# A change to a kernel

A Trainium2 kernel in raw Bass. Each change is traced through the code before it is run; then its result is given, and at the end why.

## The inputs

From the reference program:

~~~python
D_MODEL = 2048
BATCH = 1
SEQ = 512
DEPTH = 1
DEC_BATCH = 8
DEC_SEQ = 1
PAST_LEN = 256
PAGE_SIZE = 128
H_ATT = 8
DK_ATT = 64
DV_ATT = 128
H_RNN = 8
DK_RNN = 128
DV_RNN = 128
D_ATT = H_ATT * DV_ATT
D_RNN = H_RNN * DV_RNN
D_MIX = D_ATT + D_RNN
QK_ATT_W = H_ATT * 2 * DK_ATT
RNN_K_W = H_RNN * DK_RNN
IN_WIDTHS = (QK_ATT_W, QK_ATT_W, D_ATT, RNN_K_W, RNN_K_W, D_RNN, D_RNN)
D_IN = QK_ATT_W * 2 + D_ATT + RNN_K_W * 2 + D_RNN * 2
D_FF = 5632
CONV_W = 3
D_PLE = 256
ROPE_THETA = 10000.0
EPS = 1e-6
Q_BLOCK = 128
RNN_CHUNK = 16
NEG_INF = -1e30
kernel_name = "hymba_diffattn_hgrn2_convffn_step"
~~~

The reference program's inputs, by name, type and shape:

~~~text
x_prompt: float32 [1, 512, 2048]
x_sample: float32 [8, 1, 2048]
p_prompt: float32 [1, 1, 512, 256]
p_sample: float32 [1, 8, 1, 256]
cache_k: float32 [1, 20, 128, 8, 128]
cache_v: float32 [1, 20, 128, 8, 128]
state_rnn: float32 [1, 8, 8, 128, 128]
state_ffn_conv: float32 [1, 8, 2, 5632]
page_table: int32 [8, 2]
norm_mix: float32 [1, 2048]
w_in: float32 [1, 2048, 7168]
q_norm: float32 [1, 64]
k_norm: float32 [1, 64]
lam_q1: float32 [1, 64]
lam_k1: float32 [1, 64]
lam_q2: float32 [1, 64]
lam_k2: float32 [1, 64]
att_out_norm: float32 [1, 128]
rnn_out_norm: float32 [1, 128]
lower_bounds: float32 [2, 1024]
w_out: float32 [1, 2048, 2048]
norm_ffn: float32 [1, 2048]
w_gate: float32 [1, 2048, 5632]
w_up: float32 [1, 2048, 5632]
conv_w: float32 [1, 3, 5632]
conv_b: float32 [1, 5632]
w_down: float32 [1, 5632, 2048]
norm_ple: float32 [1, 2048]
w_ple_gate: float32 [1, 2048, 2048]
w_ple_proj: float32 [1, 256, 2048]
~~~

## The kernel

This version passes the check below. Parts that the changes do not touch are left out, as marked.

~~~python
from contextlib import ExitStack
import numpy as np
import concourse.bass as bass
from concourse import mybir
F32 = mybir.dt.float32
F32R = mybir.dt.float32r
I32 = mybir.dt.int32
ALU = mybir.AluOpType
ACT = mybir.ActivationFunctionType
AX = mybir.AxisListType
P = 128
D = 2048
SEQ = 512
NS = 8
T = SEQ + NS
TH = T // 2
KT = D // P
HEADS = 8
DK = 64
PAGE = 128
PAGES = 2
NPG = NS * PAGES
PAST = PAGE * PAGES
D_FF = 5632
FB = D_FF // P
GROUPS = 4
GF = FB // GROUPS
PLE = 256
CHUNK = 16
NCH = SEQ // CHUNK
CPB = P // CHUNK
EPS = 1e-6
LAM_INIT = 0.8 - 0.6
FINITE = 3e38
SCALE = DK ** -0.5
KC = 8
DOWN_TILES = (6, 5)
GATE_TILES = 6
BLOCK_AT = {"q": 0, "k": 1024, "v": 2048, "f": 4096, "i": 5120, "r": 3072, "g": 6144}
BLOCKS = list(BLOCK_AT)
HEAD_CHUNKS = 2 * len(BLOCKS)
OUT_CHUNKS = 2 * KT
FF_CHUNKS = 4 * GF
DOWN_CHUNKS = 2 * KT
GROUP_CHUNKS = FF_CHUNKS + DOWN_CHUNKS
PLE_CHUNKS = 3 * KT
C_OUT = HEADS * HEAD_CHUNKS
C_RNN = C_OUT + KT
C_FFN = C_OUT + OUT_CHUNKS
C_PLE = C_FFN + GROUPS * GROUP_CHUNKS
C_END = C_PLE + PLE_CHUNKS
ATTENTION = {
    5: ["ssq_q"], 7: ["rot_q"], 9: ["ssq_k"],
    13: ["rot_k", "pages0"], 14: ["pages1", "v_nat"], 15: ["k_nat", "score0"],
    16: ["s_score"], 17: ["score1"], 18: ["w0"], 19: ["s_prob", "score2", "w1"],
    21: ["score3"], 22: ["w2"], 24: ["w3", "s_out"], 25: ["s_turn", "att_out"], 27: ["ssq_a"],
}
RECURRENCE = {
    3: ["i_nat"], 5: ["kh_nat", "intra"], 6: ["upd0"], 8: ["upd1", "rnn0"], 10: ["upd2", "rnn1"],
    12: ["upd3", "rnn2"], 15: ["rnn3"], 16: ["s_upd"], 18: ["s_rnn"], 20: ["ssq_r"],
}
HALVES = 2 * HEAD_CHUNKS
K_PAGES_AT = {True: {10: range(NPG)}, False: {6: range(0, 6), 8: range(6, 11), 10: range(11, NPG)}}
V_PAGES_AT = {18: range(0, 6), 20: range(6, 11), 22: range(11, NPG)}
def tasks_of(attention, recurrence):
    plan = []
    for s in range(HALVES):
        plan.append((RECURRENCE.get(s, []) if recurrence else []) + (ATTENTION.get(s, []) if attention else []))
    return plan
def late_parts(plan, s):
    late = ["late_" + name for name in plan[s - 1] if name.startswith("score")] if s > 0 else []
    return (["late_ssq_r"] if s > 1 and "ssq_r" in plan[s - 2] else []) + late
class Scratch:
    def __init__(self):
        self.base = [0, 0]
    def place(self, names):
        names = list(names) + (["pad"] if len(names) % 2 else [])
        self.at = {n: (i % 2, i // 2) for i, n in enumerate(names)}
        self.per = len(names) // 2
        self.start = list(self.base)
        self.padded = names[-1] == "pad"
    def close(self, times):
        self.base = [b + times * self.per for b in self.start]
    def last(self, it):
        return 1, it * self.per + self.start[1]
    def place_ffn(self):
        self.at = {"c_old": (0, 0), "c_new": (1, 0)}
        self.per = 1
        self.start = list(self.base)
        self.padded = False
    def close_ffn(self):
        self.base = [self.start[0] + GROUPS, self.start[1] + FB]
    def task(self, name, it=0):
        b, i = self.at[name]
        return b, it * self.per + (self.start[b] + i + 1)
ROWS_A = {"norm_mix": 0, "norm_ffn": 16, "norm_ple": 32, "lb0": 48, "lb1": 56, "q": 64, "k": 65, "att": 66, "rnn": 67}
NROWS_A = 68
COL_CW = [NROWS_A, NROWS_A + FB, NROWS_A + 2 * FB, NROWS_A + 3 * FB]
NCOLS = NROWS_A + 4 * FB
FF_STEPS = 4
EARLY_CHUNKS = 4
POOL_TILES = 8
SUM_EARLY = KT - POOL_TILES
EARLY_SPLITS = {KC - 1: 1, KC + 4: 2}
_K = {}
_n = 0
for _name, _w in (("ident", P), ("ones", P), ("eps", 1),
                  ("swap", P), ("ones64", P), ("cos", T), ("sin", T),
                  ("causal", SEQ), ("restart", SEQ), ("chunk_pairs", P), ("chunk_of", CPB),
                  ("pad_q", NS * 16), ("delta8", NS * NS), ("delta_p", NS), ("pairs", NS),
                  ("coef", 2), ("maps", 2)):
    _K[_name] = (_n, _w)
    _n += _w
NCONST = _n
NKEPT = _K["swap"][0]
def constants():
    c = np.zeros((P, NCONST), np.float32)
    def put(name, a):
        at, w = _K[name]
        c[: a.shape[0], at:at + w] = a
    p = np.arange(P)
    put("ident", np.eye(P, dtype=np.float32))
    swap = np.zeros((P, P), np.float32)
    for d in range(P):
        if d % DK < DK // 2:
            swap[d + DK // 2, d] = -1.0
        else:
            swap[d - DK // 2, d] = 1.0
    put("swap", swap)
    put("ones64", (p[:, None] // DK == p[None, :] // DK).astype(np.float32))
    put("ones", np.ones((P, P), np.float32))
    half = DK // 2
    inv = (np.float32(1.0) / np.power(np.float32(10000.0), np.arange(half, dtype=np.float32) * np.float32(2.0 / DK))).astype(np.float32)
    pos = np.concatenate([np.arange(SEQ), np.full(NS, PAST)]).astype(np.float32)
    ang = (inv[p % half][:, None] * pos[None, :]).astype(np.float32)
    put("cos", np.cos(ang).astype(np.float32))
    put("sin", np.sin(ang).astype(np.float32))
    causal = np.zeros((P, SEQ), np.float32)
    causal[:, SEQ - P:] = np.where(p[None, :] <= p[:, None], 0.0, -1e30)
    put("causal", causal)
    put("restart", np.tile((np.arange(SEQ) % CHUNK != 0).astype(np.float32), (P, 1)))
    same = p[:, None] // CHUNK == p[None, :] // CHUNK
    put("chunk_pairs", (same & (p[:, None] <= p[None, :])).astype(np.float32))
    put("chunk_of", (p[:, None] // CHUNK == np.arange(CPB)[None, :]).astype(np.float32))
    pad = np.zeros((P, NS, NS, 2), np.float32)
    for b in range(NS):
        for m in range(2):
            pad[m * DK:(m + 1) * DK, b, b, m] = 1.0
    put("pad_q", pad.reshape(P, -1))
    put("delta8", np.tile(np.eye(NS, dtype=np.float32).reshape(1, -1), (P, 1)))
    put("delta_p", np.eye(NS, dtype=np.float32))
    put("pairs", (np.arange(16)[:, None] // 2 == np.arange(NS)[None, :]).astype(np.float32))
    put("coef", np.stack([np.arange(16) % 2 == 0, -(np.arange(16) % 2.0)], 1).astype(np.float32))
    put("eps", np.full((P, 1), EPS, np.float32))
    put("maps", np.stack([p < DK, p >= DK], 1).astype(np.float32))
    return c
def program(nc, a, o):
    ctx = ExitStack()
    early, heads, late = ExitStack(), ExitStack(), ExitStack()
    def sem(name):
        return ctx.enter_context(nc.semaphore(name))
    def sb(name, shape, dt=F32, into=ctx):
        return into.enter_context(nc.sbuf_tensor(name, shape, dt))
    mix_d = nc.dram_tensor("mix_scratch", [KT, P, T], F32, kind="Internal").ap()
    xt_d = nc.dram_tensor("x_scratch", [KT, P, T], F32, kind="Internal").ap()
    const = sb("const", [P, NKEPT])
    vecs = sb("vecs", [P, NCOLS])
    act_hi = sb("act_hi", [P, KT, T], F32R)
    act_lo = sb("act_lo", [P, KT, T], F32R)
    w_raw = sb("w_raw", [P, 2, KC, P])
    w_hi = sb("w_hi", [P, 2, KC, P], F32R)
    w_lo = sb("w_lo", [P, 2, KC, P], F32R)
    R = sb("R", [P, T])
    sq_sum = sb("sq_sum", [P, T])
    sqx = sb("sqx", [P, 2, T])
    pad_out = sb("pad_out", [32, 1])
    def K(name):
        at, w = _K[name]
        return const[:, at:at + w] if at < NKEPT else tables[:, at - NKEPT:at - NKEPT + w]
    def vec(row, n=1):
        return vecs[:, row:row + n]
    ident = K("ident")
    x_nat = sb("x_nat", [P, 4, D], into=early)
    xs_nat = sb("xs_nat", [NS, D], into=early)
    xT0 = sb("xT0", [P, KT, T], into=early)
    sq_pool = sb("sq_pool", [P, T], into=early)
    rows_a = sb("rows_a", [P, P], into=early)
    rows_b = sb("rows_b", [P, 2, P], into=early)
    early.close()
    def hb(name, shape, dt=F32):
        return sb(name, shape, dt, heads)
    kT = hb("kT", [P, NS, PAST + 1])
    q_map = hb("q_map", [P, 2, SEQ])
    score = hb("score", [P, 2, SEQ])
    wgt = hb("wgt", [P, SEQ])
    wT = hb("wT", [P, 10, P])
    k_pages = hb("k_pages", [P, NPG, P])
    k_nat = hb("k_nat", [P, 5, P])
    v_nat = hb("v_nat", [P, 5, P])
    coef = hb("coef", [16, 1])
    lb = hb("lb", [P, HEADS])
    oml = hb("oml", [P, HEADS])
# ... lines 203 to 255 left out
    def lt(name, shape, dt=F32):
        return sb(name, shape, dt, late)
# ... lines 258 to 271 left out
    conv_old = sb("conv_old", [P, GF, NS, 2], into=ffn_)
    conv_new = conv_in[0:10]
    ffn_.close()
    gate = sb("gate", [P, T], into=ple_)
    y_t = sb("y_t", [P, 2, T], into=ple_)
    y_nat = sb("y_nat", [P, 2, 5, P], into=ple_)
    ple_.close()
    late.close()
    G = [ctx.enter_context(nc.psum_tensor(f"product{i}", [P, 2, 512], F32)) for i in range(2)]
    M = [ctx.enter_context(nc.psum_tensor(f"scratch{i}", [P, 2, 512], F32)) for i in range(2)]
    w_landed = [sem(f"w_landed{i}") for i in range(2)]
    w_hi_ready, w_lo_ready, w_used = sem("w_hi_ready"), sem("w_lo_ready"), sem("w_used")
    g_free = [sem(f"product{i}_free") for i in range(2)]
    full = [sem(f"scratch{i}_full") for i in range(2)]
    free = [sem(f"scratch{i}_free") for i in range(2)]
    S = {}
    def flag(name):
        if name not in S:
            S[name] = sem(name)
        return S[name]
    def two(ap):
        return ap.rearrange("p (a b) -> p a b", a=2)
    def flat(ap):
        return ap.rearrange("p a b -> p (a b)")
    def m_wide(b):
        return M[b][:, :, 0:TH]
    scratch = Scratch()
    plans = [tasks_of(True, False), tasks_of(True, True), tasks_of(False, True)]
    spans = [(0, 1), (1, HEADS), (HEADS, HEADS + 1)]
    PER_HEAD = [4, 3]
    g_out = [HEADS * 4, HEADS * 3]
    g_rnn = [x + KT // 2 for x in g_out]
    g_ffn = [x + KT // 2 for x in g_rnn]
    g_per_group = GF + KT // 2
    g_ple = [x + GROUPS * g_per_group for x in g_ffn]
    early_names = ["rows_a", "rows_b", "xs"] + [f"x{t}{i}" for t in range(4) for i in range(2)] + ["ssx"]
    def phases(visit):
        scratch.base = [0, 0]
        scratch.place(early_names)
        visit("early", None)
        scratch.close(1)
        for plan, (h0, h1) in zip(plans, spans):
            names = [n for slot in plan for n in slot]
            scratch.place(names)
            visit("heads", (plan, h0, h1))
            scratch.close(h1 - h0)
        scratch.place(["p_turn", "ps_turn", "ss_out"])
        visit("out", None)
        scratch.close(1)
        scratch.place_ffn()
        visit("ffn", None)
        scratch.close_ffn()
        scratch.place(["ss_ffn"])
        visit("mid", None)
        scratch.close(1)
        scratch.place(["pp0", "y0", "pp1", "y1"])
        visit("ple", None)
        scratch.close(KT // 2)
    def evacuated(name, h):
        blk = BLOCKS.index(name)
        g = blk % 2
        return g_free[g], h * PER_HEAD[g] + (blk // 2 + 1)
    def read(name, it):
        b, v = scratch.task(name, it)
        return free[b], v
    block = ctx.enter_context(nc.Block())
    @block.sync
    def _(sp):
        w_in = a["w_in"][0].rearrange("(k p) m -> p k m", p=P)
        w_out = a["w_out"][0].rearrange("(k p) m -> p k m", p=P)
        w_gate = a["w_gate"][0].rearrange("(k p) m -> p k m", p=P)
        w_up = a["w_up"][0].rearrange("(k p) m -> p k m", p=P)
        w_down = a["w_down"][0].rearrange("(k p) m -> p k m", p=P)
        w_pg = a["w_ple_gate"][0].rearrange("(k p) m -> p k m", p=P)
        w_pp = a["w_ple_proj"][0].rearrange("(k p) m -> p k m", p=P)
        def load(c, slot, w, k0, n, col):
            src = w[:, bass.ds(k0, n), bass.ds(col, P)]
            if not isinstance(c, int) or c >= 2:
                sp.wait_ge(w_hi_ready, c - 1)
                sp.wait_ge(w_lo_ready, c - 1)
            sp.dma_start(w_raw[:, slot, 0:n, :], src).then_inc(w_landed[slot], 16)
        def setup():
            sp.dma_start(const[:, :], a["consts"][:, 0:NKEPT]).then_inc(flag("const_in"), 16)
            rows = [("norm_mix", 0, 16), ("norm_ffn", 16, 16), ("norm_ple", 32, 16)]
            for name, r, n in rows:
                sp.dma_start(rows_a[r:r + n, :], a[name][0].rearrange("(b p) -> b p", p=P)).then_inc(flag("rows_in"), 16)
            sp.dma_start(rows_a[48:64, :], a["lower_bounds"].rearrange("r (b p) -> (r b) p", p=P)).then_inc(flag("rows_in"), 16)
            for name, r in (("q_norm", 64), ("k_norm", 65)):
                for m in range(2):
                    sp.dma_start(rows_a[r:r + 1, m * DK:(m + 1) * DK], a[name]).then_inc(flag("rows_in"), 16)
            for name, r in (("att_out_norm", 66), ("rnn_out_norm", 67)):
                sp.dma_start(rows_a[r:r + 1, :], a[name]).then_inc(flag("rows_in"), 16)
            for j in range(4):
                src = a["conv_w"][0, j] if j < 3 else a["conv_b"][0]
                sp.dma_start(rows_b[(j % 2) * FB:(j % 2 + 1) * FB, j // 2, :], src.rearrange("(b p) -> b p", p=P)).then_inc(flag("rows_in"), 16)
            sp.dma_start(xs_nat[:, :], a["x_sample"].rearrange("b t d -> (b t) d")).then_inc(flag("xs_in"), 16)
            for t in range(4):
                for i in range(2):
                    cols = slice(i * (D // 2), (i + 1) * (D // 2))
                    sp.dma_start(x_nat[:, t, cols], a["x_prompt"][0, t * P:(t + 1) * P, cols]).then_inc(flag(f"x_in{t}{i}"), 16)
            load(0, 0, w_in, 0, KC, BLOCK_AT["q"])
            load(1, 1, w_in, KC, KC, BLOCK_AT["q"])
            sp.dma_start(tables[:, :], a["consts"][:, NKEPT:]).then_inc(flag("tables_in"), 16)
            for n, name in enumerate(("lam_q1", "lam_k1", "lam_q2", "lam_k2")):
                sp.dma_start(lamv[:, n, :], a[name].to_broadcast([P, DK])).then_inc(flag("lam_in"), 16)
            sp.dma_start(pages_sb[:, :], a["page_table"].rearrange("b n -> (b n)").rearrange("(o n) -> o n", o=1)).then_inc(flag("pages_in"), 16)
            load(2, 0, w_in, 0, KC, BLOCK_AT["k"])
            load(3, 1, w_in, KC, KC, BLOCK_AT["k"])
            sp.wait_ge(flag("pages_in"), 16)
        def weights(h, s):
            if s % 2 == 0:
                j = s // 2
                name = BLOCKS[j // 2]
                load(h * HEAD_CHUNKS + j, j % 2, w_in, (j % 2) * KC, KC, h * P + BLOCK_AT[name])
        def x_back(k):
            if k % HEADS < HEADS - 1:
                sp.wait_ge(flag("act_lo_ready"), KT + k + 1)
            sp.dma_start(xT[:, k, :], xt_d[k]).then_inc(flag(f"x_back{k}"), 16)
        def mix_back(k):
            sp.dma_start(xT[:, k, :], mix_d[k]).then_inc(flag(f"mix_in{k}"), 16)
        def step(plan, it, h, r, pages):
            attention = any("ssq_q" in x for x in plan)
            recurrence = any("ssq_r" in x for x in plan)
            for s in range(HALVES):
                if attention and (not isinstance(h, int) or s >= 2 * EARLY_CHUNKS):
                    weights(h, s)
                if not attention and s % 2 == 0:
                    j = s // 2
                    if j >= 2:
                        load(C_OUT + j, j % 2, w_out, 0, KC, j * P)
                    if j == 2:
                        for k in range(HEADS - 1):
                            x_back(k)
                    if 4 <= j < 4 + HEADS - 1:
                        x_back(HEADS + j - 4)
                if attention and s == (10 if r is None else 6):
                    if r is None:
                        sp.wait_ge(flag("xT_written"), 16)
                        sp.wait_ge(flag("act_lo_ready"), KT)
                        sp.wait_ge(flag("sq_sum_done"), SUM_EARLY)
                    else:
                        sp.wait_ge(flag("mix_a_done"), h)
                if attention and s in K_PAGES_AT[r is None]:
                    for n in K_PAGES_AT[r is None][s]:
                        sp.dma_start(k_pages[:, n, :], a["cache_k"][0, bass.ds(pages[n], 1), :, bass.ds(h, 1), :].rearrange("g t h d -> (g t) (h d)")).then_inc(flag("k_pages_in"), 16)
                if attention and s == 18:
                    for x in ("pages0", "pages1"):
                        b, v = scratch.task(x, it)
                        sp.wait_ge(full[b], v)
                if attention and s in V_PAGES_AT:
                    for n in V_PAGES_AT[s]:
                        sp.dma_start(v_pages[:, n, :], a["cache_v"][0, bass.ds(pages[n], 1), :, bass.ds(h, 1), :].rearrange("g t h d -> (g t) (h d)")).then_inc(flag("v_pages_in"), 16)
                if recurrence and s == 8:
                    if not attention:
                        sp.wait_ge(flag("mix_a_done"), HEADS)
                    sp.dma_start(s_state[:, :, :], a["state_rnn"][0, :, bass.ds(r, 1), :, :].rearrange("b h k v -> k (b h) v")).then_inc(flag("s_state_in"), 16)
        pages = []
        def visit(what, arg):
            if what == "early":
                setup()
                for n in range(NPG):
                    pages.append(sp.value_load(pages_sb[0:1, n:n + 1], min_val=0, max_val=a["cache_k"].shape[1] - 1))
            elif what == "heads":
                plan, h0, h1 = arg
                if h0 == 0:
                    step(plan, 0, 0, None, pages)
                elif h1 == HEADS:
                    with sp.Fori(h0, h1) as h:
                        step(plan, h - 1, h, h - 1, pages)
                    load(C_OUT, 0, w_out, 0, KC, 0)
                    load(C_OUT + 1, 1, w_out, 0, KC, P)
                    b, v = scratch.task("w3", HEADS - 2)
                    sp.wait_ge(full[b], v)
                    sp.wait_ge(flag("mix_a_out"), (HEADS - 1) * 16)
                    for k in range(HEADS - 1):
                        mix_back(k)
                    b, v = scratch.task("att_out", HEADS - 2)
                    sp.wait_ge(full[b], v)
                    sp.wait_ge(flag("mix_r_out"), (HEADS - 1) * 16)
                    sp.wait_ge(flag("k_nat_out"), HEADS * 32)
                    sp.wait_ge(flag("v_nat_out"), HEADS * 32)
                    for k in range(HEADS, KT - 1):
                        mix_back(k)
                    x_back(HEADS - 1)
                    x_back(KT - 1)
                else:
                    step(plan, 0, HEADS, HEADS - 1, pages)
            elif what == "out":
                for n in range(HALVES // 2, KT):
                    load(C_OUT + n, n % 2, w_out, 0, KC, n * P)
                for n in range(2):
                    load(C_RNN + n, n, w_out, KC, KC, n * P)
                sp.wait_ge(flag("act_lo_ready"), 2 * KT)
                sp.wait_ge(flag("s_state_out"), HEADS * 16)
                sp.wait_ge(flag("state_out"), HEADS * 16)
                sp.dma_start(o["conv_sample"][0, :, 0, :], a["state_ffn_conv"][0, :, 1, :]).then_inc(flag("conv_out"), 16)
                for j in range(4):
                    sp.dma_start(p_nat[:, j, :], a["p_prompt"][0, 0, j * P:(j + 1) * P, :]).then_inc(flag("p_in"), 16)
                sp.dma_start(p_nat[0:NS, 4, :], a["p_sample"][0, :, 0, :]).then_inc(flag("p_in"), 16)
                with sp.Fori(1, KT // 2) as it:
                    for n in range(2):
                        load(it * 2 + (C_RNN + n), n, w_out, KC, KC, it * (2 * P) + n * P)
            elif what == "ffn":
                with sp.Fori(0, GROUPS) as g:
                    def ffn_chunk(f, j):
                        w = w_gate if j < 2 else w_up
                        load(g * GROUP_CHUNKS + f * 4 + (C_FFN + j), j % 2, w, (j % 2) * KC, KC, g * (GF * P) + f * P)
                    ffn_chunk(0, 0)
                    ffn_chunk(0, 1)
# ... lines 481 to 488 left out
                    with sp.Fori(0, KT // 2) as m:
                        for j in range(4):
                            k0, n = ((0, 6), (6, 5))[j % 2]
                            load(g * GROUP_CHUNKS + m * 4 + (C_FFN + FF_CHUNKS + j), j % 2, w_down, g * GF + k0, n, m * (2 * P) + (j // 2) * P)
            elif what == "ple":
                with sp.Fori(0, KT // 2) as m:
                    for j in range(6):
                        c, col = m * 6 + (C_PLE + j), m * (2 * P) + (j // 3) * P
                        if j % 3 < 2:
                            load(c, j % 2, w_pg, (j % 3) * GATE_TILES, GATE_TILES, col)
                        else:
                            n = KT - 2 * GATE_TILES
                            load(c, j % 2, w_pg, 2 * GATE_TILES, n, col)
                            sp.dma_start(w_raw[:, j % 2, n:GATE_TILES, :], w_pp[:, :, bass.ds(col, P)]).then_inc(w_landed[j % 2], 16)
                sp.wait_ge(flag("y_out0"), KT * 16)
# ... lines 504 to 507 left out
    def _(pe):
        def split_ready(c):
            pe.wait_ge(w_lo_ready, c + 1)
        def product_free(g, n):
            if not isinstance(n, int) or n > 0:
                pe.wait_ge(g_free[g], n)
# ... lines 514 to 526 left out
        def turn(out, in_, n):
            if n <= 32:
                return pe.matmul(out, in_, ident[0:n, 0:n], start=True, stop=True)
            return pe.transpose(out, in_, ident[0:n, 0:n])
        def wide(name, it, waits, lhsT, rhs):
            wide_into(task(name, it, waits), lhsT, rhs)
        def wide_into(b, lhsT, rhs):
            for half in range(2):
                mm = pe.matmul(M[b][:, half, 0:TH], lhsT, rhs[:, half * TH:(half + 1) * TH], start=True, stop=True)
            mm.then_inc(full[b], 1)
# ... lines 537 to 648 left out
        def pad(it):
            if scratch.padded:
                b = task("pad", it)
                pe.matmul(M[b][0:32, 0, 0:64], ident[:, 0:32], ident[:, 0:64], start=True, stop=True).then_inc(full[b], 1)
# ... lines 653 to 681 left out
        def sum_of_squares(n):
            b, v = sum_task
            pe.wait_ge(free[b], v - 1)
            pe.wait_ge(flag("sq_sum_done"), n)
            wide_into(b, K("ones"), sq_sum)
        def part(g, slot, j0, k0, n, first, last, hi, lo, wait_k=None, wait_last=None):
            return passes(G[g], slot, j0, k0, n, first, last, hi, lo, wait_k, wait_last)
# ... lines 689 to 702 left out
        def full_product(g, n_free, c, sizes, hi, lo, wait_k=None, slot0=0, k0=0, wait_last=None):
            product_free(g, n_free)
            k = k0
            for j, n in enumerate(sizes):
                split_ready(c + j)
                slot = (slot0 + j) % 2
                mm = part(g, slot, 0, k, n, j == 0, j == len(sizes) - 1, hi, lo,
                          None if wait_k is None else (wait_k[0], wait_k[1] + k),
                          wait_last if j == len(sizes) - 1 else None)
                mm.then_inc(w_used, 1)
                k += n
        sum_task = None
        def visit(what, arg):
# ... lines 716 to 747 left out
            elif what == "out":
                for n in range(HALVES // 2, KT):
                    full_product(n % 2, g_out[n % 2] + n // 2, C_OUT + n, (KC,), act_hi, act_lo, slot0=n % 2)
                def out_product(it, x, wait_k=None):
                    full_product(x, it + g_rnn[x], it * 2 + (C_RNN + x), (KC,), act_hi, act_lo, wait_k, x, KC)
                out_product(0, 0, ("act_lo_ready", KT + 1))
                out_product(0, 1)
# ... lines 755 to 771 left out
            elif what == "ffn":
                with pe.Fori(0, GROUPS) as g:
                    def ff_block(f, first):
                        n = g * GF + f
                        for x in range(2):
                            full_product(x, g * g_per_group + f + g_ffn[x], g * GROUP_CHUNKS + f * 4 + (C_FFN + 2 * x), (KC, KC), act_hi, act_lo,
                                         ("act_lo_ready", 2 * KT + 1) if first and x == 0 else None)
                            if first and x == 0:
                                b = task("c_old", g, [("conv_in", g * 16 + 16)])
                                for i in range(GF):
                                    mm = turn(M[b][:, 0, i * 16:(i + 1) * 16], conv_in[:, i * P:(i + 1) * P], 16)
                                mm.then_inc(full[b], 1)
                        b = task("c_new", n, [], [(g_free[0], g * g_per_group + f + (g_ffn[0] + 1))])
                        turn(M[b][0:10, 0, 0:P], ffg[:, SEQ:SEQ + 10], P).then_inc(full[b], 1)
# ... lines 786 to 797 left out
                def y_turn(x, m):
                    b = task(f"y{x}", m, [("y_done", m * 2 + (x + 1))])
                    for j in range(4):
                        turn(M[b][:, 0, j * P:(j + 1) * P], y_t[:, x, j * P:(j + 1) * P], P)
                    turn(M[b][0:NS, 1, 0:P], y_t[:, x, SEQ:T], P).then_inc(full[b], 1)
# ... lines 803 to 826 left out
    CP = (PAST + 1)
    def pages_view(b):
        return M[b][:, :, :].rearrange("p a (y t) -> p (a y) t", y=2)
    def column(tile, k, n=1):
        return tile[:, bass.ds(k, n), :].rearrange("p a b -> p (a b)")
    @block.scalar
    def _(act):
        def split(c, c2, slot, n=KC):
            act.wait_ge(w_landed[slot], c2 * 16 + 16)
            if not isinstance(c, int) or c >= 2:
                act.wait_ge(w_used, c - 1)
            act.activation(w_hi[:, slot, 0:n, :], w_raw[:, slot, 0:n, :], ACT.Copy).then_inc(w_hi_ready, 1)
        def take(name, it, waits=()):
            b, v = scratch.task(name, it)
            act.wait_ge(full[b], v)
            for f, n in waits:
                act.wait_ge(flag(f), n)
            return b
        def func(out, in_, f, **kw):
            return act.activation(out, in_, f, **kw)
# ... lines 847 to 941 left out
        def write_mix(name, h, tile, row):
            act.wait_ge(flag(f"{name}_done"), h + 1)
            act.dma_start(mix_d[bass.ds(row, 1), :, :].rearrange("k p t -> p (k t)"), tile[:, :]).then_inc(flag(f"{name}_out"), 16)
        def mixed(k, src):
            func(act_hi[:, k, :], src, ACT.Copy).then_inc(flag("act_hi_ready"), 1)
        def mixed_back(k):
            act.wait_ge(flag(f"mix_in{k}"), 16)
            mixed(k, xT[:, k, :])
# ... lines 950 to 1013 left out
        def operand(k, src, gain):
            func(act_hi[:, k, :], src, ACT.Copy, scale=gain).then_inc(flag("act_hi_ready"), 1)
        def squares(n, slot, src):
            if not isinstance(n, int) or n >= 2:
                act.wait_ge(flag("sq_sum_done"), n - 1)
            func(sqx[:, slot, :], src, ACT.Square).then_inc(flag("squares"), 1)
        def norm(name):
            b = take(name, 0)
            func(two(R[:, :]), m_wide(b), ACT.Ln, scale=1.0 / D, bias=K("eps")).then_inc(free[b], 1)
            act.wait_ge(free[b], scratch.task(name, 0)[1])
            func(R[:, :], R[:, :], ACT.Exp, scale=-0.5).then_inc(flag("R_ready"), 1)
        def write_x(t0, t1, *tasks):
            for name in tasks:
                act.wait_ge(*read(name, 0))
            act.dma_start(xt_d.rearrange("k p t -> p k t")[:, :, t0:t1], xT0[:, :, t0:t1]).then_inc(flag("xT_written"), 16)
# ... lines 1029 to 1069 left out
                def out_product(it, x):
                    split(it * 2 + (C_RNN + x + 2), it + (C_RNN // 2 + 1), x)
                    act.wait_ge(g_free[x], it + (g_rnn[x] + 1))
                    squares(it * 2 + (SUM_EARLY + x), x, column(xT, it * 2 + x))
# ... lines 1074 to 1098 left out
                        def two_chunks(x):
                            for j in (2 * x + 2, 2 * x + 3):
                                split(g * GROUP_CHUNKS + f * 4 + (cb + j), g * (GROUP_CHUNKS // 2) + f * 2 + (c2 + j // 2), j % 2)
# ... lines 1102 to 1134 left out
                def sp_(m, j):
                    c2 = (0, 0, 2, 1, 3, 3)[j % 6] + 4 * (j // 6)
                    split(m * 6 + (C_PLE + j), m * 4 + (C_PLE // 2 + c2), j % 2, GATE_TILES)
                def y_out(x, m):
                    n = m * 2 + x
                    b = take(f"y{x}", m)
                    if not isinstance(m, int) or m > 0:
                        act.wait_ge(flag(f"y_out{x}"), m * 32)
                    func(y_nat[:, x, 0:4, :], M[b][:, 0, :].rearrange("p (j d) -> p j d", j=4), ACT.Copy)
                    func(y_nat[0:NS, x, 4, :], M[b][0:NS, 1, 0:P], ACT.Copy).then_inc(free[b], 1)
                    act.wait_ge(free[b], scratch.task(f"y{x}", m)[1])
                    cols = bass.ds(n * P, P)
                    act.dma_start(o["y_prompt"][0].rearrange("(j p) d -> p j d", p=P)[:, :, cols], y_nat[:, x, 0:4, :]).then_inc(flag(f"y_out{x}"), 16)
                    act.dma_start(o["y_sample"][:, 0, cols], y_nat[0:NS, x, 4, :]).then_inc(flag(f"y_out{x}"), 16)
                def ple(m, x, before, last=False):
                    sp_(m, 3 * x + 2)
                    if before is not None:
                        y_out(*before)
                    if not last:
                        sp_(m, 3 * x + 3)
                        sp_(m, 3 * x + 4)
                    act.wait_ge(g_free[x], m + (g_ple[x] + 1))
                    func(gate[:, :], gate[:, :], ACT.Sigmoid).then_inc(flag("gate_done"), 1)
# ... lines 1158 to 1168 left out
    def _(dve):
        def low(c, slot, n=KC):
            dve.wait_ge(w_hi_ready, c + 1)
            dve.tensor_tensor(flat(w_lo[:, slot, 0:n, :]), flat(w_raw[:, slot, 0:n, :]), flat(w_hi[:, slot, 0:n, :]).bitcast(F32),
                              ALU.subtract).then_inc(w_lo_ready, 1)
        def take(name, it, waits=()):
            b, v = scratch.task(name, it)
            dve.wait_ge(full[b], v)
            for f, n in waits:
                dve.wait_ge(flag(f), n)
            return b
        def evacuate(name, h, z):
            blk = BLOCKS.index(name)
            dve.wait_ge(w_used, h * HEAD_CHUNKS + 2 * blk + 2)
            dve.tensor_tensor(two(z[:, :]), G[blk % 2][:, :, 0:TH], two(R[:, :]), ALU.mult).then_inc(g_free[blk % 2], 1)
# ... lines 1184 to 1288 left out
                        t.then_inc(flag("state_done"), 1)
                    else:
                        t.then_inc(free[b], 1)
                if j == 3:
                    dve.wait_ge(*read("i_nat", it))
                    dve.tensor_tensor(s_iexp[:, :, :], i_nat[0:NS, 4:5, :].broadcast_to([NS, NS, P]),
                                      K("delta_p")[0:NS, :].unsqueeze(2).broadcast_to([NS, NS, P]), ALU.mult).then_inc(flag("s_iexp_done"), 1)
            elif name == "s_upd":
                b = take(name, it, [("f_s_done", m), ("s_state_in", r * 16 + 16)])
                for y in range(NS):
                    t = dve.scalar_tensor_tensor(s_state[:, y, :], s_state[:, y, :], f_s[:, y:y + 1],
                                                 M[b][:, y // 4, (y % 4) * P:(y % 4 + 1) * P], ALU.mult, ALU.add)
                t.then_inc(free[b], 1)
            elif name == "late_ssq_r":
                dve.wait_ge(flag("rr_r"), m)
                dve.scalar_tensor_tensor(r_o[:, :], r_o[:, :], vec(ROWS_A["rnn"]), rr[:, :], ALU.mult, ALU.mult).then_inc(flag("r_normed"), 1)
                dve.wait_ge(flag("r_normed"), m)
                dve.wait_ge(flag("r_gate"), m)
                dve.tensor_tensor(mix_r[:, :], r_o[:, :], z_g[:, :], ALU.mult).then_inc(flag("mix_r_done"), 1)
        def step(plan, it, h, r):
            for s in range(HALVES):
                if h is not None and s % 4 == 0 and s > 0:
                    name = BLOCKS[s // 4 - 1]
                    evacuate(name, h, {"q": z_q, "k": z_k, "v": z_v, "f": z_f, "i": z_i, "r": z_r}[name])
                if r is not None and s == 0:
                    evacuate("g", r, z_g)
                if h is None and s % 2 == 0 and s > 0:
                    out_sum(s // 2 - 1)
                if h is None and s == 0:
                    for k in range(4):
                        mixed(k, xT[:, k, :])
                if s % 2 == 0 and (r is not None or s >= 2 * EARLY_CHUNKS - 2):
                    j = s // 2 + 1
                    low((HEADS if h is None else h) * HEAD_CHUNKS + j, j % 2)
                if r is not None and s == 0:
                    small("ssq_a", it, r, None)
                for name in late_parts(plan, s):
                    small(name, it, h, r)
                if h is None and s == 0:
                    for k in range(4, HEADS - 1):
                        mixed(k, xT[:, k, :])
                    mixed(HEADS - 1, mix_a[:, :])
                if h is None and s % 2 == 0 and 2 <= s < 2 * HEADS:
                    k = HEADS + s // 2 - 1
                    mixed(k, xT[:, k, :])
                if h is None and s == 24:
                    mixed(KT - 1, mix_r[:, :])
                if r is not None and s == 0:
                    dve.wait_ge(flag("sig_f"), r + 1)
                    dve.tensor_scalar(z_f[:, :], z_f[:, :], oml[:, bass.ds(r, 1)], lb[:, bass.ds(r, 1)], ALU.mult, ALU.add).then_inc(flag("f_done"), 1)
                    dve.wait_ge(flag("f_done"), r + 1)
                    dve.tensor_copy(f_s[:, :], z_f[:, SEQ:T]).then_inc(flag("f_s_done"), 1)
                    dve.tensor_scalar(r_k[:, :], r_k[:, :], oml[:, bass.ds(r, 1)], None, ALU.mult).then_inc(flag("r_k_done"), 1)
                    dve.wait_ge(flag("sig_g"), r + 1)
                    dve.tensor_tensor(z_g[:, :], z_g[:, :], r_g[:, :], ALU.mult).then_inc(flag("r_gate"), 1)
                    dve.wait_ge(flag("log_f"), r + 1)
                    dve.tensor_tensor_scan(r_b[:, :], K("restart"), r_kh[:, :], 0.0, ALU.mult, ALU.add).then_inc(flag("scan_done"), 1)
                    dve.wait_ge(flag("scan_done"), r + 1)
                    rb = r_b[:, :].rearrange("p (c t) -> p c t", t=CHUNK)
                    dve.tensor_tensor(r_kh[:, :].rearrange("p (c t) -> p c t", t=CHUNK),
                                      rb[:, :, CHUNK - 1:CHUNK].broadcast_to([P, NCH, CHUNK]), rb, ALU.subtract).then_inc(flag("b_left"), 1)
                for name in plan[s]:
                    if name != "ssq_a":
                        small(name, it, h, r)
            if r is not None and h is not None:
                dve.wait_ge(flag("state_out"), r * 16 + 16)
                dve.wait_ge(flag("mix_r_out"), r * 16 + 16)
        def mixed(k, src):
            dve.wait_ge(flag("act_hi_ready"), KT + k + 1)
            dve.tensor_tensor(act_lo[:, k, :], src, act_hi[:, k, :].bitcast(F32), ALU.subtract).then_inc(flag("act_lo_ready"), 1)
        def out_sum(n):
            dve.wait_ge(w_used, C_OUT + n + 1)
            dve.wait_ge(flag(f"x_back{n}"), 16)
            dve.tensor_tensor(two(xT[:, n, :]), G[n % 2][:, :, 0:TH], two(xT[:, n, :]), ALU.add).then_inc(g_free[n % 2], 1)
        def operand(k, src, gain, n):
            dve.wait_ge(flag("act_hi_ready"), n)
            dve.scalar_tensor_tensor(act_lo[:, k, :], src, gain, act_hi[:, k, :].bitcast(F32), ALU.mult, ALU.subtract).then_inc(flag("act_lo_ready"), 1)
        def add_squares(n, slot):
            dve.wait_ge(flag("squares"), n + 1)
            if not isinstance(n, int) or n > 0:
                dve.wait_ge(flag("sq_sum_done"), n)
            dve.tensor_tensor(sq_sum[:, :], sq_sum[:, :], sqx[:, slot, :], ALU.add).then_inc(flag("sq_sum_done"), 1)
        def zero_sum(n):
            dve.memset(sq_sum[:, :], 0.0).then_inc(flag("sum_zeroed"), 1)
            dve.wait_ge(flag("sum_zeroed"), n)
        def pad(it):
            if scratch.padded:
                b = take("pad", it)
                dve.tensor_copy(pad_out[:, :], M[b][0:32, 0, 0:1]).then_inc(free[b], 1)
        def visit(what, arg):
            if what == "early":
                b = take("rows_a", 0)
                dve.tensor_copy(vecs[:, 0:NROWS_A], M[b][:, 0, 0:NROWS_A]).then_inc(free[b], 1)
                b = take("rows_b", 0)
                dve.tensor_copy(vecs[:, NROWS_A:NCOLS], M[b][:, 0, 0:4 * FB]).then_inc(free[b], 1)
                dve.wait_ge(*read("rows_a", 0))
                dve.wait_ge(*read("rows_b", 0))
                for t in range(4):
                    b = take(f"x{t}1", 0)
                    dve.tensor_copy(xT0[:, 8:16, t * P:(t + 1) * P], M[b][:, :, :].rearrange("p a (y c) -> p (a y) c", y=4)).then_inc(free[b], 1)
                low(0, 0)
                dve.wait_ge(*read("x31", 0))
                for k in range(KT):
                    operand(k, xT0[:, k, :], vec(ROWS_A["norm_mix"] + k), k + 1)
                    if k in EARLY_SPLITS:
                        low(EARLY_SPLITS[k], EARLY_SPLITS[k] % 2)
                dve.wait_ge(flag("pool_sum"), 2 * POOL_TILES - 1)
                for k in range(SUM_EARLY):
                    add_squares(k, k % 2)
                    if k == KT // 2 - 1:
                        low(3, 1)
                dve.wait_ge(flag("xT_written"), 16)
                dve.wait_ge(flag("tables_in"), 16)
                dve.wait_ge(flag("lam_in"), 64)
                for i in range(2):
                    dve.tensor_tensor_reduce(lamv[:, 2 * i, :], lamv[:, 2 * i, :], lamv[:, 2 * i + 1, :], 1.0, 0.0,
                                             ALU.mult, ALU.add, lams[:, i:i + 1]).then_inc(flag("setup_a"), 1)
                rows = [vec(ROWS_A[x], HEADS) for x in ("lb0", "lb1")]
                dve.tensor_tensor(lbt[:, 2, :], rows[0], rows[1], ALU.max).then_inc(flag("lb_max"), 1)
                dve.wait_ge(flag("lb_max"), 1)
                for i in range(2):
                    dve.tensor_tensor(lbt[:, i, :], rows[i], lbt[:, 2, :], ALU.subtract).then_inc(flag("setup_a"), 1)
                dve.wait_ge(flag("setup_e"), 2)
                dve.tensor_tensor(lam[:, :], lams[:, 2:3], lams[:, 3:4], ALU.subtract).then_inc(flag("setup_d"), 1)
                dve.wait_ge(flag("setup_d"), 1)
                dve.tensor_scalar(lam[:, :], lam[:, :], LAM_INIT, None, ALU.add).then_inc(flag("setup_d"), 1)
                dve.wait_ge(flag("setup_d"), 2)
                dve.scalar_tensor_tensor(coef[:, :], K("coef")[0:16, 1:2], lam[0:16, 0:1], K("coef")[0:16, 0:1], ALU.mult, ALU.add).then_inc(flag("setup_d"), 1)
                dve.tensor_tensor(lbt[:, 2, :], lbt[:, 0, :], lbt[:, 1, :], ALU.add).then_inc(flag("setup_d"), 1)
                dve.wait_ge(flag("setup_d"), 4)
                dve.reciprocal(lbt[:, 1, :], lbt[:, 2, :]).then_inc(flag("setup_d"), 1)
                dve.wait_ge(flag("setup_d"), 5)
                dve.tensor_tensor(lb[:, :], lbt[:, 0, :], lbt[:, 1, :], ALU.mult).then_inc(flag("setup_d"), 1)
                dve.wait_ge(flag("setup_d"), 6)
                dve.tensor_scalar(oml[:, :], lb[:, :], -1.0, 1.0, ALU.mult, ALU.add).then_inc(flag("setup_d"), 1)
                dve.tensor_scalar(gain_a[:, :], vec(ROWS_A["att"]), 1.0 - LAM_INIT, None, ALU.mult).then_inc(flag("setup_d"), 1)
                dve.wait_ge(flag("setup_d"), 8)
                dve.wait_ge(flag("R_ready"), 1)
                dve.wait_ge(flag("zeros_set"), 2)
            elif what == "heads":
                plan, h0, h1 = arg
                if h0 == 0:
                    step(plan, 0, 0, None)
                elif h1 == HEADS:
                    with dve.Fori(h0, h1) as h:
                        step(plan, h - 1, h, h - 1)
                else:
                    step(plan, 0, None, HEADS - 1)
            elif what == "out":
                for n in range(HALVES // 2 - 1, KT):
                    out_sum(n)
                    low(C_OUT + n + 2, n % 2)
                zero_sum(1)
                def out_product(it, x):
                    dve.wait_ge(w_used, it * 2 + (C_RNN + x + 1))
                    dve.wait_ge(g_free[x], it + g_rnn[x])
                    dve.tensor_tensor(two(column(xT, it * 2 + x)), G[x][:, :, 0:TH], two(column(xT, it * 2 + x)), ALU.add).then_inc(g_free[x], 1)
                    low(it * 2 + (C_RNN + x + 2), x)
                    add_squares(it * 2 + (SUM_EARLY + x), x)
                with dve.Fori(0, KT // 4) as it:
                    for x in range(2):
                        out_product(it, x)
                dve.wait_ge(flag("pT_hi_done"), 1)
                dve.tensor_tensor(pT_lo[:, :, :], pT[:, :, :], pT_hi[:, :, :].bitcast(F32), ALU.subtract).then_inc(flag("pT_lo_done"), 1)
                with dve.Fori(KT // 4, KT // 2) as it:
                    for x in range(2):
                        out_product(it, x)
                pad(0)
                for k in range(KT):
                    operand(k, xT[:, k, :], vec(ROWS_A["norm_ffn"] + k), 2 * KT + k + 1)
                dve.wait_ge(flag("R_ready"), 2)
            elif what == "ffn":
                dve.memset(ffg[:, 0:2], 0.0).then_inc(flag("conv_zero"), 1)
                dve.wait_ge(flag("conv_zero"), 1)
                with dve.Fori(0, GROUPS) as g:
                    with dve.Fori(0, GF) as f:
                        n = g * GF + f
                        c0 = g * GROUP_CHUNKS + f * 4
                        def w(i):
                            return vecs[:, bass.ds(n + COL_CW[i], 1)]
                        def linked(ins, v):
                            ins.then_inc(flag("ff_step"), 1)
                            dve.wait_ge(flag("ff_step"), n * FF_STEPS + v)
                        low(c0 + (C_FFN + 2), 0)
                        dve.wait_ge(w_used, c0 + (C_FFN + 2))
                        b, v = scratch.task("c_new", n)
                        dve.wait_ge(full[b], v - 1)
                        dve.tensor_tensor(two(ffg[:, 2:T + 2]), G[0][:, :, 0:TH], two(R[:, :]), ALU.mult).then_inc(g_free[0], 1)
                        low(c0 + (C_FFN + 3), 1)
                        dve.wait_ge(g_free[0], g * g_per_group + f + (g_ffn[0] + 1))
                        linked(dve.tensor_scalar(ffc[:, :], ffg[:, 2:T + 2], w(2), w(3), ALU.mult, ALU.add), 1)
                        linked(dve.scalar_tensor_tensor(ffc[:, 0:SEQ], ffg[:, 1:SEQ + 1], w(1), ffc[:, 0:SEQ], ALU.mult, ALU.add), 2)
                        linked(dve.scalar_tensor_tensor(ffc[:, 0:SEQ], ffg[:, 0:SEQ], w(0), ffc[:, 0:SEQ], ALU.mult, ALU.add), 3)
                        cb, cv = scratch.task("c_old", g)
                        dve.wait_ge(free[cb], cv)
                        old = conv_old[:, bass.ds(f, 1), :, :].rearrange("p f b w -> p (f b) w")
                        past = [old[:, :, i:i + 1].rearrange("p b o -> p (b o)") for i in range(2)]
                        linked(dve.scalar_tensor_tensor(ffc[:, SEQ:T], past[1], w(1), ffc[:, SEQ:T], ALU.mult, ALU.add), 4)
                        dve.scalar_tensor_tensor(ffc[:, SEQ:T], past[0], w(0), ffc[:, SEQ:T], ALU.mult, ALU.add).then_inc(flag("ffc_done"), 1)
                        low(c0 + (C_FFN + 4), 0)
                        dve.wait_ge(w_used, c0 + (C_FFN + 4))
                        dve.tensor_tensor(two(ffu[:, :]), G[1][:, :, 0:TH], two(R[:, :]), ALU.mult).then_inc(g_free[1], 1)
                        low(c0 + (C_FFN + 5), 1)
                        dve.wait_ge(g_free[1], g * g_per_group + f + (g_ffn[1] + 1))
                        dve.wait_ge(flag("silu_done"), n + 1)
# ... lines 1494 to 1497 left out
                    with dve.Fori(0, KT // 2) as m:
                        for x in range(2):
                            c0 = g * GROUP_CHUNKS + m * 4
                            low(c0 + (C_FFN + FF_CHUNKS + 2 * x + 2), 0)
                            dve.wait_ge(w_used, c0 + (C_FFN + FF_CHUNKS + 2 * x + 2))
                            col = column(xT, m * 2 + x)
                            dve.tensor_tensor(two(col), G[x][:, :, 0:TH], two(col), ALU.add).then_inc(g_free[x], 1)
                            low(c0 + (C_FFN + FF_CHUNKS + 2 * x + 3), 1)
                            dve.wait_ge(flag("sum_zeroed"), g + 2)
                            add_squares(g * KT + m * 2 + (SUM_EARLY + KT + x), x)
# ... lines 1508 to 1512 left out
            elif what == "ple":
                def ple(m, x, last=False):
                    n = m * 2 + x
                    c = C_PLE + 3 * x
                    low(m * 6 + (c + 2), x % 2, GATE_TILES)
                    if not last:
                        low(m * 6 + (c + 3), (x + 1) % 2, GATE_TILES)
                    dve.wait_ge(w_used, m * 6 + (c + 3))
                    dve.tensor_tensor(two(gate[:, :]), G[x][:, :, 0:TH], two(R[:, :]), ALU.mult).then_inc(g_free[x], 1)
                    if not last:
                        low(m * 6 + (c + 4), x % 2, GATE_TILES)
                    b = take(f"pp{x}", m)
                    dve.wait_ge(flag("gate_done"), n + 1)
# ... lines 1526 to 1540 left out
    def _(pool):
# ... lines 1542 to 1557 left out
        def visit(what, arg):
            if what == "early":
                for name in ("xs", "x31", "x30"):
                    pool.wait_ge(*read(name, 0))
                for i in range(POOL_TILES):
                    x = xT0[:, SUM_EARLY + i, :]
                    dst = sq_sum if i == 0 else sq_pool
# ... lines 1565 to 1587 left out
_INS = ["x_prompt", "x_sample", "p_prompt", "p_sample", "cache_k", "cache_v", "state_rnn", "state_ffn_conv", "page_table",
        "norm_mix", "w_in", "q_norm", "k_norm", "lam_q1", "lam_k1", "lam_q2", "lam_k2", "att_out_norm", "rnn_out_norm",
        "lower_bounds", "w_out", "norm_ffn", "w_gate", "w_up", "conv_w", "conv_b", "w_down", "norm_ple", "w_ple_gate",
        "w_ple_proj"]
_OUTS = {
# ... lines 1593 to 1603 left out
def kernel(**inputs):
# ... lines 1605 to 1608 left out
    for name in _INS + ["consts"]:
        x = constants() if name == "consts" else np.ascontiguousarray(inputs[name])
        arrays[f"in_{name}"] = x
        a[name] = nc.dram_tensor(f"in_{name}", x.shape, mybir.dt.from_np(x.dtype), kind="ExternalInput").ap()
    for name, shape in _OUTS.items():
        o[name] = nc.dram_tensor(f"out_{name}", shape, F32, kind="ExternalOutput").ap()
# ... lines 1615 to 1618 left out
~~~

## The check

Each version is built for the chip and then run in the instruction-level simulator with its race detector on. The run must end, and the outputs must be finite and agree with the reference within bounds. A version can fail by a data race, a semaphore race, a deadlock, NaN or inf, wrong values, a read of memory that it has not written, or a refusal by the build. The simulator fills memory that was never written with NaN and refuses most reads of bytes that still belong to an earlier tile.

## Change 1, to the kernel above

~~~diff
--- before.py
+++ after.py
@@ -99,7 +99,7 @@
 NCOLS = NROWS_A + 4 * FB
 FF_STEPS = 4
 EARLY_CHUNKS = 4
-POOL_TILES = 8
+POOL_TILES = 7
 SUM_EARLY = KT - POOL_TILES
 EARLY_SPLITS = {KC - 1: 1, KC + 4: 2}
 _K = {}
@@ -369,7 +369,8 @@
                 for i in range(2):
                     cols = slice(i * (D // 2), (i + 1) * (D // 2))
                     sp.dma_start(x_nat[:, t, cols], a["x_prompt"][0, t * P:(t + 1) * P, cols]).then_inc(flag(f"x_in{t}{i}"), 16)
-            load(0, 0, w_in, 0, KC, BLOCK_AT["q"])
+                if t == 1:
+                    load(0, 0, w_in, 0, KC, BLOCK_AT["q"])
             load(1, 1, w_in, KC, KC, BLOCK_AT["q"])
             sp.dma_start(tables[:, :], a["consts"][:, NKEPT:]).then_inc(flag("tables_in"), 16)
             for n, name in enumerate(("lam_q1", "lam_k1", "lam_q2", "lam_k2")):
@@ -1386,7 +1387,8 @@
                 for t in range(4):
                     b = take(f"x{t}1", 0)
                     dve.tensor_copy(xT0[:, 8:16, t * P:(t + 1) * P], M[b][:, :, :].rearrange("p a (y c) -> p (a y) c", y=4)).then_inc(free[b], 1)
-                low(0, 0)
+                    if t == 2:
+                        low(0, 0)
                 dve.wait_ge(*read("x31", 0))
                 for k in range(KT):
                     operand(k, xT0[:, k, :], vec(ROWS_A["norm_mix"] + k), k + 1)
~~~

### Trace

1. The hunks, in order.
 - `POOL_TILES` goes from 8 to 7, so `SUM_EARLY` goes from 8 to 9. This touches `xT0` tile 8, `sqx` slots, `sq_sum`, `sq_pool`, and `pool_sum`, `squares`, `sq_sum_done`.
 - `load(0, 0, ...)` moves into the `t` loop at `t == 1`: `w_raw` slot 0, `w_landed[0]`.
 - `low(0, 0)` moves into the DVE copy loop at `t == 2`: `w_lo`, `w_hi`, `w_raw` slot 0, `w_hi_ready`, `w_lo_ready`.

2. Coverage of the sum. Pool squares `xT0[:, SUM_EARLY + i, :]` for i = 0..6, which is tiles 9..15. ACT and DVE cover k = 0..8. All 16 tiles are counted once.

3. Pool count. DVE waits `pool_sum` for `2 * POOL_TILES - 1` = 13. With i = 0 going to `sq_sum` and six further tiles each a square and an add, the count is 1 + 12 = 13; the old one was 1 + 14 = 15. The increments themselves are left out, but the pattern agrees with both numbers.

4. Does ACT square tile 8 before it is written? DVE writes tiles 8..15 in the `x{t}1` copies, and earlier ACT squared only tiles 0..7. `squares(8, ...)` waits `sq_sum_done >= 7`. The seventh increment is DVE's `add_squares(6)`, which DVE reaches after `dve.wait_ge(*read("x31", 0))`. The four bank-0 copies are therefore complete. Column writes for `xs` are ordered through `act_hi_ready` 16, which ACT's operands gave. Closed by `sq_sum_done`.

5. Slot parity. Early k = 8 uses slot 0. In the out phase `squares(it*2 + (SUM_EARLY + x), x, ...)` starts with n = 9, also in slot 0, but waits only `sq_sum_done >= 8`. Can it overwrite slot 0 while `add_squares(8)` reads it? The wait alone does not exclude that. Between them ACT takes the early sum from PE, and PE's `sum_of_squares` waits `sq_sum_done >= n`. The printed sync wait uses `SUM_EARLY`; PE's early argument is left out. In addition ACT waits `g_free[0] >= g_rnn[0] + 1`, from DVE work behind `R_ready` and all heads. The read is long finished and ordered.

6. Later trips: n = 10, slot 1, waits 9, past add 7; n = 11, slot 0, waits 10, past add 9. The last out trip is n = 24, slot 1. FFN starts at n = 9 + 16 = 25, slot 0, and waits 24, past add 23. DVE waits `squares >= n + 1` on matching numbers. No slot collides.

7. Does the extra trip deadlock with `low(3, 1)` at k = 7? `squares(8)` needs add 6, which is before that `low`. Even if ACT puts `split(3)` after its squares, it gets there; add 8 then follows. Closed.

8. Reuse of early memory. `xT0` and `sq_pool` lie under head buffers. Sync waits `xT_written`, `act_lo_ready` KT and `sq_sum_done` SUM_EARLY = 9 before the first pages, so the ninth square's read of `xT0` is covered. Pool's zeroing waits are left out.

9. Moved load. `if t == 1` stands after the inner `i` loop, so it runs once. `load` with c = 0 has no wait; it raises `w_landed[0]` to 16 as before. `load(2, 0, ...)` still waits `w_hi_ready` and `w_lo_ready` at 1 before reusing slot 0. Only queue position changes, and no consumer relies on completion order between these loads.

10. Moved `low(0, 0)`. DVE waits `w_hi_ready >= 1` before copying `x31`. Banks: `x21` is bank 0, use 4; `x30` bank 1, use 4; `x31` bank 0, use 5. PE can fill `x30` and `x31`, because DVE already freed `x21`. Does ACT need the `x31` copy before `split(0)`? Its early lines are left out. If `split(0)` came after ACT's wait on `x31`, a cycle would form. ACT's own `x{t}0` takes are on bank 1 and do not need it; its operands for k >= 8 do. Split 1 is paired with k = 7 and split 2 with k = 12, so split 0 before operand 0 is the consistent place, though a wait on `x31` ahead of it is not excluded.

11. Data of that `low`: it reads `w_raw` and `w_hi` slot 0 behind `w_hi_ready`, and first writes `w_lo` slot 0. `w_lo_ready` still rises in the order 0, 1, 2, 3.

12. Weighing. Counts, parity and coverage follow `SUM_EARLY`. The riskiest new access is ACT's read of `xT0` tile 8, closed by `sq_sum_done >= 7`. The remaining risk is ACT's unseen place for `split(0)`, which would give a hang. The forecast is a pass.

Verdict before the run: it passes the check (chance of passing: 84 in 100).

### Result

The version passed the check.

## Why change 1 passed

A near version deadlocked:

~~~text
DeadlockException: Deadlock detected!
simulate(): machine quiescent with 42 timeline(s) still parked — deadlock:
  core 0 I-1245: parked on SemWait { wait: SyncWait { sync_type: semaphore, id: 103, ant_name: Some("w_lo_ready"), wait_mode: sem_ge_imm, wait_value: Some(4), wait_reg: None }, receive_overhead_ns: 29 }
  core 0 I-1262: parked on Devic
~~~

From that version to this one:

~~~diff
--- before.py
+++ after.py
@@ -100,5 +100,5 @@
 FF_STEPS = 4
 EARLY_CHUNKS = 4
-POOL_TILES = 10
+POOL_TILES = 7
 SUM_EARLY = KT - POOL_TILES
 EARLY_SPLITS = {KC - 1: 1, KC + 4: 2}
@@ -370,5 +370,6 @@
                     cols = slice(i * (D // 2), (i + 1) * (D // 2))
                     sp.dma_start(x_nat[:, t, cols], a["x_prompt"][0, t * P:(t + 1) * P, cols]).then_inc(flag(f"x_in{t}{i}"), 16)
-            load(0, 0, w_in, 0, KC, BLOCK_AT["q"])
+                if t == 1:
+                    load(0, 0, w_in, 0, KC, BLOCK_AT["q"])
             load(1, 1, w_in, KC, KC, BLOCK_AT["q"])
             sp.dma_start(tables[:, :], a["consts"][:, NKEPT:]).then_inc(flag("tables_in"), 16)
@@ -1387,5 +1388,6 @@
                     b = take(f"x{t}1", 0)
                     dve.tensor_copy(xT0[:, 8:16, t * P:(t + 1) * P], M[b][:, :, :].rearrange("p a (y c) -> p (a y) c", y=4)).then_inc(free[b], 1)
-                low(0, 0)
+                    if t == 2:
+                        low(0, 0)
                 dve.wait_ge(*read("x31", 0))
                 for k in range(KT):
~~~

The place most easily broken is the fourth `low` of the early phase. It stands inside the square loop: `for k in range(SUM_EARLY)` with `if k == KT // 2 - 1: low(3, 1)`. `KT` is 16, so the trigger is k = 7, a number that does not follow `SUM_EARLY`. The rule comes from the code: `SUM_EARLY` must be at least 8, or the DVE never issues `low(3, 1)` and the low part of chunk 3 is never made.

Here `POOL_TILES = 7` gives `SUM_EARLY` 9, the loop runs k = 0..8, and k = 7 issues `low(3, 1)`. `low(0, 0)`, the `EARLY_SPLITS` pair and this one bring `w_lo_ready` to 4.

The near version had `POOL_TILES = 10`, so `SUM_EARLY` was 6 and k ended at 5. `low(3, 1)` was never issued, so the early phase raised `w_lo_ready` only to 3. The next printed `low`, for chunk 4, would raise it to 4, but it first waits for `w_hi_ready` at 5. The ACT lines that decide this wait are left out; the message shows that 4 was never reached. The message shows I-1245 parked on `w_lo_ready` with wait value 4. That likely is `split_ready(3)` on PE, though `load(5, ...)` waits for 4 too; the message names no engine. The passing kernel before the change had `SUM_EARLY` 8, whose last trip is exactly k = 7. The moved `load` and `low(0, 0)` alter positions only and do not bear on the fault.

On a chip. No chip run of this version is shown, and a pass in the simulator leaves that open.

The trace in hindsight. The forecast was right. Step 7 came nearest: it placed `low(3, 1)` at k = 7 and had `squares(8)` and add 8 complete around it, but asked only whether an extra trip could block. It did not say that the trigger is fixed while the loop length moves, which is what the near version shows. Step 12's "Counts, parity and coverage follow `SUM_EARLY`" passes over that same constant. Step 10 gives a wrong reason for `x30`: the freed `x21` is on bank 0 and lets PE fill only `x31`, while `x30` is on bank 1 and needs `x20` freed, which by the trace is ACT's take. Its conclusion is not harmed, because the moved `low(0, 0)` does not hold back that take unless ACT's left-out order does. The 13 for `pool_sum`, the wait of 7 for `squares(8)`, and n = 24 and 25 recount correctly. Steps 3, 4, 5, 7, 8 and 10 rested partly on left-out lines. The pass settles, for the simulator, step 10's doubt about a cycle through `split(0)` and step 7's about ACT's order.

To carry over. When a constant that sets a loop's length changes, check every `if k == ...` inside that loop whose trigger is computed from another constant, and count the increments it issues against the waits on them.
